# A change to a kernel

A Trainium2 kernel in raw Bass. Each change is traced through the code before it is run; then its result is given, and at the end why.

## The inputs

From the reference program:

~~~python
D_MODEL = 1024
BATCH = 1
SEQ = 512
DEPTH = 2
DEC_BATCH = 8
DEC_SEQ = 16
PAST_LEN = 1024
CHUNK = 64
N_HEADS = 16
HEAD_DIM = D_MODEL // N_HEADS
SB_BLOCK = 128
POOL_WINDOWS = (2, 4, 8, 16)
N_POOL_GROUPS = len(POOL_WINDOWS)
POOL_GROUP = D_MODEL // N_POOL_GROUPS
POOL_MAX = max(POOL_WINDOWS)
D_FF = ((8 * D_MODEL // 3 + 255) // 256) * 256
PLE_DIM = 256
N_POOL = (DEPTH + 1) // 2
N_SB = DEPTH // 2
ALPHA = (2.0 * DEPTH) ** 0.25
BETA = (8.0 * DEPTH) ** -0.25
LN_EPS = 1e-5
SB_SCALE = 1.0 / math.sqrt(HEAD_DIM)
kernel_name = "streaming_pool_stickbreak_hybrid"
_drawn_inputs = setup_inputs
def setup_inputs(seed: int = 0) -> dict:
    key = jax.random.key(seed)
    ks = jax.random.split(key, 20)
    nrm = jax.random.normal
    f32 = jnp.float32
    return {
        "x_prompt": nrm(ks[0], (BATCH, SEQ, D_MODEL), f32),
        "x_sample": nrm(ks[1], (DEC_BATCH, DEC_SEQ, D_MODEL), f32),
        "cache_k": nrm(ks[2], (N_SB, DEC_BATCH, PAST_LEN, N_HEADS, HEAD_DIM), f32),
        "cache_v": nrm(ks[3], (N_SB, DEC_BATCH, PAST_LEN, N_HEADS, HEAD_DIM), f32),
        "state_pool": nrm(ks[4], (N_POOL, DEC_BATCH, POOL_MAX - 1, D_MODEL), f32),
        "p_prompt": nrm(ks[5], (DEPTH, BATCH, SEQ, PLE_DIM), f32),
        "p_sample": nrm(ks[6], (DEPTH, DEC_BATCH, DEC_SEQ, PLE_DIM), f32),
        "ln_g": 1.0 + 0.02 * nrm(ks[7], (DEPTH, 4, D_MODEL), f32),
        "ln_b": 0.02 * nrm(ks[8], (DEPTH, 4, D_MODEL), f32),
        "ffn_w1": nrm(ks[9], (DEPTH, 2, D_MODEL, D_FF), f32) * D_MODEL ** -0.5,
        "ffn_w3": nrm(ks[10], (DEPTH, 2, D_MODEL, D_FF), f32) * D_MODEL ** -0.5,
        "ffn_w2": nrm(ks[11], (DEPTH, 2, D_FF, D_MODEL), f32) * (D_FF ** -0.5 * BETA),
        "pool_w": nrm(ks[12], (N_POOL, N_POOL_GROUPS, POOL_GROUP, POOL_GROUP), f32) * (POOL_GROUP ** -0.5 * BETA),
        "pool_scale": 1.0 + 0.02 * nrm(ks[13], (N_POOL, D_MODEL), f32),
        "sb_w_in": nrm(ks[14], (N_SB, D_MODEL, 3 * D_MODEL), f32) * D_MODEL ** -0.5,
        "sb_w_out": nrm(ks[15], (N_SB, D_MODEL, D_MODEL), f32) * (D_MODEL ** -0.5 * BETA),
        "ple_w_gate": nrm(ks[16], (DEPTH, D_MODEL, D_MODEL), f32) * D_MODEL ** -0.5,
        "ple_b_gate": 0.02 * nrm(ks[17], (DEPTH, D_MODEL), f32),
        "ple_w_proj": nrm(ks[18], (DEPTH, PLE_DIM, D_MODEL), f32) * (PLE_DIM ** -0.5 * BETA),
    }
def setup_inputs(seed=0):
    import zlib
    import numpy as np
    out = dict(_drawn_inputs(seed))
    spreads = {}
    factors = {'pool_scale': 23.673, 'ple_b_gate': 27.28}
    for name, (base, spread) in spreads.items():
        noise = np.random.default_rng([zlib.crc32(name.encode()), seed]).standard_normal(out[name].shape)
        drawn = base * np.exp(spread * noise) if base else spread * noise
        out[name] = __import__('jax').numpy.asarray(drawn.astype(out[name].dtype))
    for name, factor in factors.items():
        out[name] = (out[name] * factor).astype(out[name].dtype)
    return out
~~~

## The kernel

This version passes the check below. Parts that the changes do not touch are left out, as marked.

~~~python
from contextlib import ExitStack
import concourse.bass as bass
from concourse import mybir
P = 128
D_MODEL = 1024
SEQ = 512
DEPTH = 2
DEC_BATCH = 8
DEC_SEQ = 16
PAST = 1024
HEADS = 16
HEAD_DIM = D_MODEL // HEADS
WINDOWS = (2, 4, 8, 16)
PREV = max(WINDOWS) - 1
# ... lines 15 to 20 left out
TOKENS = SEQ + DEC_BATCH * DEC_SEQ
TILES = TOKENS // P
PROMPT_TILES = SEQ // P
HALF = TOKENS // 2
# ... lines 25 to 27 left out
PAIRS = HEADS // 2
SLOT = 12
EXT = PREV + SEQ + DEC_BATCH * (PREV + DEC_SEQ)
SEG = PREV + DEC_SEQ
KEY_BLOCKS = PAST // P
F32 = mybir.dt.float32
F32R = mybir.dt.float32r
I32 = mybir.dt.int32
# ... lines 36 to 49 stand in the diff
        self.n, self.half, self.pairs, self.then = n, half, pairs, then
        self.base = {}
        self.landed = 0
        self.after = None
def plan_stages():
    stages = []
    def add(kind, chunks=(0, 0), **more):
# ... lines 57 to 62 left out
    for layer in range(DEPTH):
        pool = layer % 2 == 0
        last = layer == DEPTH - 1
# ... lines 66 to 85 left out
        after = [s for s in stages[stages.index(st) + 1:] if s.chunks[0]]
        st.after = after[0].chunks if after else None
# ... lines 88 to 118 left out
def streaming_trunk(nc, x_prompt, x_sample, cache_k, cache_v, state_pool, p_prompt, p_sample, ln_g, ln_b, ffn_w1,
# ... lines 120 to 125 left out
    with ExitStack() as ctx:
        def sb(name, shape, dt=F32):
            return ctx.enter_context(nc.sbuf_tensor(name, shape, dt))
        def sem(name):
            return ctx.enter_context(nc.semaphore(name))
# ... lines 131 to 133 left out
        w_hi = sb("w_hi", [P, 2, SLOT, P], F32R)
        w_lo = sb("w_lo", [P, 2, SLOT, P], F32R)
        act = sb("act", [P, TOKENS])
        ident = sb("ident", [P, P])
        ident_r = sb("ident_r", [P, P], F32R)
        neg_tri = sb("neg_tri", [P, P])
        neg_ones = sb("neg_ones", [P, P])
        mask_f = sb("mask_f", [P, 2, P])
# ... lines 142 to 148 stand in the diff
        rstd = sb("rstd", [P, TILES])
        gate_b = sb("gate_b", [P, DEPTH, DC])
# ... lines 151 to 157 stand in the diff
        def place(where, name, shape, dt=F32, at=None):
            nbytes = 4
            for n in shape[1:]:
                nbytes *= n
            start = used.get(where.name, 0) if at is None else at
            used[where.name] = start + nbytes
            assert used[where.name] <= sizes[where.name], (name, used[where.name], sizes[where.name])
            base = nc.lookup_mls(where.name).memorylocations[0].addr
            return nc.alloc_sbuf_tensor_at(name, shape, dt, offset=base + start)
# ... lines 167 to 170 left out
        win = [place(at_xt, f"win{n}", [P, EXT + 1]) for n in range(2)]
        g_b = place(at_gb, "g_b", [P, D_MODEL])
        b_b = place(at_gb, "b_b", [P, D_MODEL])
        q_t = place(at_gb, "q_t", [P, TOKENS], at=0)
        k_t = place(at_gb, "k_t", [P, TOKENS])
        k_tok = place(at_gb, "k_tok", [P, TILES, P])
        h_hi = place(at_arena, "h_hi", [P, FH, TOKENS], F32R)
        h_lo = place(at_arena, "h_lo", [P, FH, TOKENS], F32R)
# ... lines 179 to 194 stand in the diff
        const_step = sem("const_step")
        const_r = sem("const_r")
        x_loaded = sem("x_loaded")
# ... lines 198 to 231 left out
        k_loaded = [sem("k_loaded0"), sem("k_loaded1")]
        v_loaded = [sem("v_loaded0"), sem("v_loaded1")]
        aux_full = [sem("aux_full_a"), sem("aux_full_v")]
        aux_free = [sem("aux_free_a"), sem("aux_free_v")]
        q_blk_zero = sem("q_blk_zero")
        q_blk_done = sem("q_blk_done")
        z_full = sem("z_full")
# ... lines 239 to 245 stand in the diff
        ot_act = sem("ot_act")
        ot_dve = sem("ot_dve")
        kv_stored = sem("kv_stored")
# ... lines 249 to 252 left out
        def block_source(st, s, i):
# ... lines 254 to 269 left out
            col = bass.ds(i * P, P)
# ... lines 271 to 285 left out
        kc = cache_k[0].rearrange("b (k p) h d -> p b k (h d)", p=P)
        vc = cache_v[0].rearrange("b (k p) h d -> p b k (h d)", p=P)
        def attend_pool(pool, st):
            after(pool, evac_dve, st.base["evac_dve"])
            pool.memset(q_blk[:], 0.0).then_inc(q_blk_zero, 1)
            k_out = new_k_prompt[0, 0].rearrange("(t p) h d -> p t (h d)", p=P)
            v_out = new_v_prompt[0, 0].rearrange("(t p) h d -> p t (h d)", p=P)
            ks_out = new_k_sample[0].rearrange("b s h d -> (b s) (h d)")
# ... lines 294 to 318 stand in the diff
            b = st.base
            def mm(out, w, xx, start=False):
# ... lines 321 to 328 stand in the diff
                aux_wait(i, 1)
                for n, (s, chunks) in enumerate(parts):
                    for half in range(2):
                        ins = products(s, chunks, moving(xt_hi), moving(xt_lo), (6, 7), first=(n == 0),
                                       last=(n == len(parts) - 1), only=(half,))
                        if n == len(parts) - 1:
                            ins.then_inc(aux_full[half], 1)
            def project_q(i):
                uses[:] = [0, 0]
                pe.wait_ge(w_split, b["w"] + 2 * i + 1)
                project(i, [(0, [(c, c) for c in range(8)])])
            def project_v(i):
                pe.wait_ge(w_split, b["w"] + 2 * i + 2)
                project(i, [(0, [(8 + c, c) for c in range(4)]), (1, [(c, 4 + c) for c in range(4)])])
            def project_k(i):
# ... lines 344 to 350 stand in the diff
                ins.then_inc(aux_full[0], 1)
                aux_wait(i, 1)
                pe.transpose(ps[:, 7, 0:P], src[:, SEQ:], ident[:]).then_inc(aux_full[1], 1)
# ... lines 354 to 367 stand in the diff
                    z = ps[:, u % 4, :]
                    if UNITS[u][0] == "p":
                        _, h, part = UNITS[u]
                        rows = slice(HEAD_DIM * h, HEAD_DIM * (h + 1))
                        blocks = {0: [(3, 0, 0), (2, P, 0), (4, 3 * P, 1)], 1: [(1, 0, 0)], 2: [(0, 0, 0)]}[part]
                        first = True
                        for kb, at, mask in blocks:
                            stop = TOKENS if kb == 4 else SEQ
                            n = stop - kb * P
                            mm(z[:, at:at + n], k_t[rows, kb * P:(kb + 1) * P], q_t[rows, kb * P:stop], start=first)
                            ins = mm(z[:, at:at + P], ident_r[:], mask_r[:, mask, :])
                            first = False
                    else:
# ... lines 381 to 399 stand in the diff
                        ins = mm(z[:, 0:n], neg_tri[:], sp[:, at:at + n])
                        kb3, kb2, kb1 = sp[:, 0:P], sp[:, P:3 * P], sp[:, 512:896]
                        later = {0: [(2 * P, 3 * P, kb3)], 1: [(P, 3 * P, kb2), (2 * P, 3 * P, kb3)],
                                 2: [(P, 4 * P, kb1), (2 * P, 4 * P, kb2), (3 * P, 4 * P, kb3)]}[part]
                        for lo, hi, src in later:
# ... lines 405 to 419 stand in the diff
                    if UNITS[u][0] == "p":
                        _, h, part = UNITS[u]
                        rows = slice(HEAD_DIM * h, HEAD_DIM * (h + 1))
                        v = lambda kb: v_tok[:, kb, rows]
                        if part == 0:
                            mm(ps[rows, 4, 3 * P:4 * P], v(3), w[:, 0:P], start=True)
                            mm(ps[rows, 4, 2 * P:4 * P], v(2), w[:, P:3 * P])
                            ins = mm(ps[rows, 5, 0:P], v(4), w[:, 3 * P:4 * P], start=True)
                        elif part == 1:
                            ins = mm(ps[rows, 4, P:4 * P], v(1), w[:, 0:3 * P])
                        else:
                            ins = mm(ps[rows, 4, :], v(0), w)
# ... lines 432 to 459 stand in the diff
            project_q(0)
            project_v(0)
            project_k(0)
            to_tokens(0, v_t, 2)
            to_tokens(0, k_t, 3)
            pair_of_heads(0, False, False)
            with pe.Fori(1, PAIRS - 1) as i:
# ... lines 467 to 470 left out
        def _(sp):
            for t in range(PROMPT_TILES):
                sp.dma_start(x[:, t, :], xp[:, t, :]).then_inc(x_loaded, 16)
            sp.dma_start(x[:, PROMPT_TILES, :], xs).then_inc(x_loaded, 16)
            def load_blocks(st, i, wait=True):
                for s in range(2):
                    if wait:
                        sp.wait_ge(w_split, st.base["w"] + 2 * i + s - 1)
                    for c0, n, src in block_source(st, s, i):
                        sp.dma_start(w_raw[:, s, c0:c0 + n, :], src).then_inc(w_loaded[s], 16)
# ... lines 481 to 498 stand in the diff
                if st.kind != "attention":
                    if st.base["w"] == 0:
                        load_blocks(st, 0, wait=False)
                    with sp.Fori(1 if st.base["w"] == 0 else 0, iterations(st)) as i:
# ... lines 503 to 516 left out
        def _(pool):
# ... lines 518 to 526 left out
            def load_gb(st):
                for dst, src in ((g_b, ln_g), (b_b, ln_b)):
                    row = src[st.layer, st.n:st.n + 1, :]
                    pool.dma_start(dst[:, :], row.broadcast_to([P, D_MODEL])).then_inc(gb_loaded, 16)
# ... lines 531 to 535 left out
            load_gb(norms[0])
            load_p(0)
            pool.memset(ident[:], 0.0)
# ... lines 539 to 545 stand in the diff
            link(pool.affine_select(out=ident[:], in_=ident[:], compare_op=ALU.not_equal, fill=1.0, base=0,
                                    pattern=[[-1, P]], channel_multiplier=1))
            link(pool.affine_select(out=neg_tri[:], in_=neg_tri[:], compare_op=ALU.is_ge, fill=0.0, base=0,
                                    pattern=[[-1, P]], channel_multiplier=1))
            link(pool.affine_select(out=mask_f[:], in_=mask_f[:], compare_op=ALU.is_gt, fill=MASKED, base=0,
                                    pattern=[[0, 2], [1, P]], channel_multiplier=-1))
            own = mask_f[:, 1, :].rearrange("p (b s) -> p b s", s=DEC_SEQ)
# ... lines 553 to 555 left out
            for st in stages:
# ... lines 557 to 575 left out
                    after(pool, up_full, b["up_full"])
                    pool.dma_start(state_t[:, :], state_pool[0].rearrange("b r d -> (b r) d")).then_inc(state_loaded, 16)
                    pool.memset(ext[:, :, 0:PREV], 0.0).then_inc(ext_zero, 1)
# ... lines 579 to 585 stand in the diff
            pool.wait_ge(pool_stored, 16 * (1 + DEC_BATCH))
            pool.wait_ge(kv_stored, 64 * PAIRS)
            pool.wait_ge(y_stored, 32)
        @block.scalar
        def _(se):
            def cvt(st, n, s, landed_at):
                k = st.chunks[s]
                se.wait_ge(w_loaded[s], landed_at)
                se.activation(w_hi[:, s, 0:k, :], w_raw[:, s, 0:k, :], ACT.Copy).then_inc(w_hi_done, 1)
# ... lines 595 to 601 left out
            first = next(s for s in stages if s.chunks[0])
            for st in stages:
                b = st.base
                if st.kind == "norm":
                    for t in range(TILES + 1):
# ... lines 607 to 609 left out
                        if t >= 1 and st.then != "none":
# ... lines 611 to 614 left out
                            if st.then == "split":
                                se.activation(xt_hi[:, :, n * P:(n + 1) * P],
                                              tile.rearrange("p (c t) -> p c t", t=P), ACT.Copy).then_inc(x_hi_done, 1)
                            elif n < PROMPT_TILES:
                                se.activation(ext[:, :, PREV + n * P:PREV + (n + 1) * P],
                                              tile.rearrange("p (c t) -> p c t", t=P), ACT.Copy).then_inc(x_hi_done, 1)
                            else:
                                for q in range(2):
                                    cc = slice(4 * q, 4 * q + 4)
                                    own = ext[:, cc, PREV + SEQ:].rearrange("p c (b s) -> p c b s", s=SEG)
# ... lines 625 to 631 left out
                elif st.kind == "window":
                    se.wait_ge(state_full, 1)
                    for q in range(2):
                        own = ext[:, 4 * q:4 * q + 4, PREV + SEQ:].rearrange("p c (b s) -> p c b s", s=SEG)
# ... lines 636 to 638 left out
                    for c in range(DC):
                        se.wait_ge(d_done, b["d_done"] + c + 1)
                        se.activation(h_hi[:, c, 0:SEQ], ext[:, c, PREV:PREV + SEQ], ACT.Copy)
                        own = ext[:, c, PREV + SEQ:].rearrange("p (b s) -> p b s", s=SEG)
                        se.activation(h_hi[:, c, SEQ:].rearrange("p (b s) -> p b s", s=DEC_SEQ), own[:, :, PREV:],
                                      ACT.Copy).then_inc(d_hi_done, 1)
                elif st.kind == "ple":
                    for c in range(PLE // P):
                        se.wait_ge(pt_full, b["pt_full"] + c + 1)
                        se.activation(p_hi[:, c, :], ps[:, 4 + 2 * c:6 + 2 * c, :].rearrange("p b n -> p (b n)")[:, 0:TOKENS],
                                      ACT.Copy).then_inc(pt_hi_done, 1)
                elif st.kind == "pair":
                    def pair(i, last):
# ... lines 652 to 657 left out
                        dst = act[:, :].rearrange("p (t n) -> p t n", t=2)
                        if st.what == "ffn":
                            se.activation(dst, gate, ACT.Silu).then_inc(act_done, 1)
                        else:
                            se.activation(dst, gate, ACT.Sigmoid,
                                          bias=gate_b[:, st.layer, bass.ds(i, 1)]).then_inc(act_done, 1)
                        next_cvt(st, i, 0, last)
                        if st.what == "ffn":
                            se.wait_ge(prod_done, b["prod_done"] + i + 1)
                            se.activation(h_hi[:, bass.ds(i, 1), :], act[:, :].rearrange("p (a n) -> p a n", a=1),
                                          ACT.Copy).then_inc(h_hi_done, 1)
# ... lines 669 to 684 left out
                elif st.kind == "tile":
                    def tiles(i, last):
                        for s in range(2):
                            se.wait_ge(acc_full, b["acc_full"] + 2 * i + s + 1)
                            if st.half == 0:
                                src = ps[:, 4 + 2 * s:6 + 2 * s, 0:HALF]
                                dst = y_t[:, bass.ds(2 * i + s, 1), :].rearrange("p a (t n) -> p (a t) n", t=2)
                                if st.what == "pool":
                                    se.activation(dst, src, ACT.Copy, scale=scale_p[:, bass.ds(2 * i + s, 1)]).then_inc(evac_act, 1)
                                else:
                                    se.activation(dst, src, ACT.Copy, scale=0.5 if st.what == "down" else 1.0).then_inc(evac_act, 1)
                            next_cvt(st, i, s, last)
                    if st.what == "pool":
                        se.wait_ge(small_loaded, 32)
                    with se.Fori(0, DC // 2 - 1) as i:
                        tiles(i, False)
# ... lines 701 to 707 stand in the diff
                        se.activation(dst, src, ACT.Copy, scale=scale).then_inc(aux_free[0], 1)
                    def weights(i, u):
                        se.wait_ge(s_full, NU * i + u + 1)
# ... lines 711 to 717 stand in the diff
                                n = cols_of(u)
                                e = e_buf[:, u % 2, 0:n]
                                se.wait_ge(na_done, NU * i + u + 1)
                                se.activation(e, e, ACT.Exp).then_inc(el_done, 1)
                                se.wait_ge(el_done, 2 * (NU * i + u) + 1)
# ... lines 723 to 743 stand in the diff
                            aux(i + 1, 4, k_tok[:, 0:4, :], tiled=True)
                    se.preload_act_table_set("natural_log_exp_and_others")
                    aux(0, 0, q_t[:, 0:HALF], SCALE, HALF)
                    aux(0, 1, v_t[:, 0:HALF], 1.0, HALF)
                    aux(0, 2, k_t[:, 0:HALF], 1.0, HALF)
                    aux(0, 3, v_tok[:, 0:4, :], tiled=True)
                    aux(0, 4, k_tok[:, 0:4, :], tiled=True)
# ... lines 751 to 753 left out
                    se.wait_ge(ot_dve, PAIRS)
                    for c in range(DC):
                        se.activation(xt_hi[:, c, :], o_t[:, c, :], ACT.Copy).then_inc(x_hi_done, 1)
# ... lines 757 to 759 left out
        def _(ve):
# ... lines 761 to 765 left out
            def cvt(n, s, k):
                ve.wait_ge(w_hi_done, n + 1)
                ve.tensor_tensor(w_lo[:, s, 0:k, :], w_raw[:, s, 0:k, :], w_hi[:, s, 0:k, :].bitcast(F32),
                                 ALU.subtract).then_inc(w_split, 1)
# ... lines 770 to 774 left out
            first = next(s for s in stages if s.chunks[0])
# ... lines 776 to 778 left out
            for st in stages:
                b = st.base
                if st.kind == "norm":
# ... lines 782 to 792 left out
                    def normalise(t):
# ... lines 794 to 799 left out
                        ve.scalar_tensor_tensor(x[:, t, :], x[:, t, :], rstd[:, t:t + 1], b_b[:, :],
                                                ALU.mult, ALU.add).then_inc(x_norm, 1)
                    def low(t):
# ... lines 803 to 805 left out
                        ve.tensor_tensor(xt_lo[:, :, cols],
                                         ps[:, bank:bank + 2, :].rearrange("p b (c t) -> p (b c) t", t=P),
                                         xt_hi[:, :, cols].bitcast(F32), ALU.subtract).then_inc(x_lo_done, 1)
                    if st.what == "norm" and stages[stages.index(st) - 1].kind == "tile" and st.n == 1 and st.layer == 0:
                        ve.wait_ge(pool_stored, 16 * (1 + DEC_BATCH))
# ... lines 811 to 820 left out
                elif st.kind == "window":
# ... lines 822 to 824 left out
                    def window(c):
# ... lines 826 to 837 left out
                        ve.scalar_tensor_tensor(ext[:, c, PREV:], src[:, PREV:EXT], 1.0 / w, ext[:, c, PREV:],
                                                ALU.mult, ALU.subtract).then_inc(d_done, 1)
                    def low(c):
# ... lines 841 to 843 left out
                        own = ext[:, c, PREV + SEQ:].rearrange("p (b s) -> p b s", s=SEG)
                        ve.tensor_tensor(h_lo[:, c, SEQ:].rearrange("p (b s) -> p b s", s=DEC_SEQ), own[:, :, PREV:],
                                         h_hi[:, c, SEQ:].bitcast(F32).rearrange("p (b s) -> p b s", s=DEC_SEQ),
                                         ALU.subtract).then_inc(d_lo_done, 1)
# ... lines 848 to 852 left out
                elif st.kind == "ple":
                    for c in range(PLE // P):
                        ve.wait_ge(pt_hi_done, b["pt_hi"] + c + 1)
                        ve.tensor_tensor(p_lo[:, c, :], ps[:, 4 + 2 * c:6 + 2 * c, :].rearrange("p b n -> p (b n)")[:, 0:TOKENS],
                                         p_hi[:, c, :].bitcast(F32), ALU.subtract).then_inc(pt_lo_done, 1)
                elif st.kind == "pair":
                    def pair(i, last):
# ... lines 860 to 864 left out
                        if st.what == "ffn":
                            ve.tensor_tensor(gate, gate, up, ALU.mult).then_inc(prod_done, 1)
                            ve.wait_ge(h_hi_done, b["h_hi"] + i + 1)
                            ve.tensor_tensor(h_lo[:, bass.ds(i, 1), :], act[:, :].rearrange("p (a n) -> p a n", a=1),
                                             h_hi[:, bass.ds(i, 1), :].bitcast(F32), ALU.subtract).then_inc(h_lo_done, 1)
# ... lines 870 to 876 left out
                elif st.kind == "tile":
                    def tiles(i, last):
                        for s in range(2):
                            if st.half == 1:
                                ve.wait_ge(acc_full, b["acc_full"] + 2 * i + s + 1)
                                dst = y_t[:, bass.ds(2 * i + s, 1), :].rearrange("p a (t n) -> p (a t) n", t=2)
                                ve.scalar_tensor_tensor(dst, ps[:, 4 + 2 * s:6 + 2 * s, 0:HALF], 0.5, dst,
                                                        ALU.mult, ALU.add).then_inc(evac_dve, 1)
                            next_cvt(st, i, s, last)
                    if st.half == 1:
                        after(ve, evac_act, b["evac_act"])
                    with ve.Fori(0, DC // 2 - 1) as i:
                        tiles(i, False)
# ... lines 890 to 896 stand in the diff
                        if scale:
                            ve.tensor_scalar(dst, src, scale, None, ALU.mult).then_inc(aux_free[1], 1)
                        else:
# ... lines 900 to 906 stand in the diff
                                           q_t[rows, SEQ:].rearrange("p (b s) -> p b s", s=DEC_SEQ)).then_inc(q_blk_done, 1)
                    def evac_tokens(i):
                        aux(i, 3, v_tok[:, 4, :], None, P)
                        aux(i, 4, k_tok[:, 4, :], None, P)
                    def pair_of_heads(i, last):
                        def neg_abs(u):
                            n = cols_of(u)
                            ve.wait_ge(z_full, NU * i + u + 1)
                            if u >= 2:
# ... lines 916 to 943 stand in the diff
                            evac_q(i + 1)
# ... lines 945 to 950 stand in the diff
                            past = ps[rows, 5, P:P + 2 * P].rearrange("p (b h s) -> p b h s", h=2, s=DEC_SEQ)[:, :, h, :]
                            ins = ve.tensor_tensor(dst, dst, past, ALU.add)
                        ins.then_inc(ot_dve, 1)
                        ve.wait_ge(kv_stored, 64 * i + 64)
                        if not last:
# ... lines 956 to 964 left out
                    for c in range(DC):
                        ve.wait_ge(x_hi_done, b["x_hi"] + c + 1)
                        ve.tensor_tensor(xt_lo[:, c, :], o_t[:, c, :], xt_hi[:, c, :].bitcast(F32),
                                         ALU.subtract).then_inc(x_lo_done, 1)
# ... lines 969 to 971 left out
        def _(pe):
# ... lines 973 to 986 left out
            for st in stages:
# ... lines 988 to 1034 left out
                elif st.kind == "pair":
# ... lines 1036 to 1038 left out
                    def pair(i, begun):
# ... lines 1040 to 1046 left out
                        own = (xt_hi, xt_lo) if st.what == "ffn" else (p_hi, p_lo)
                        products(1, same(st.chunks[1]), moving(own[0]), moving(own[1]), (2, 3)).then_inc(up_full, 1)
# ... lines 1049 to 1105 left out
~~~

## The check

Each version is built for the chip and then run in the instruction-level simulator with its race detector on. The run must end, and the outputs must be finite and agree with the reference within bounds. A version can fail by a data race, a semaphore race, a deadlock, NaN or inf, wrong values, a read of memory that it has not written, or a refusal by the build. The simulator fills memory that was never written with NaN and refuses most reads of bytes that still belong to an earlier tile.

## Change 1, to the kernel above

~~~diff
--- before.py
+++ after.py
@@ -36,14 +36,17 @@
 SIGN = -(1 << 31)
 ALU = mybir.AluOpType
 ACT = mybir.ActivationFunctionType
-UNITS = [("p", 0, 0), ("p", 1, 0), ("s", 0), ("p", 0, 1), ("s", 1), ("p", 1, 1), ("s", 2), ("p", 0, 2), ("s", 3),
-         ("p", 1, 2)]
+UNITS = [("p", 0, 0), ("p", 1, 0), ("p", 0, 1), ("s", 0), ("p", 1, 1), ("s", 1), ("p", 0, 2), ("s", 2), ("p", 1, 2),
+         ("s", 3)]
 NU = len(UNITS)
 SAMPLE_AT = [u for u, unit in enumerate(UNITS) if unit[0] == "s"]
 PART_AT = (0, 512, 896)
 PART_COLS = (512, 384, 512)
-AUX = 13
-RSTEPS = KEY_BLOCKS + 1
+SB = 4
+AUX = (13, 14)
+TOTALS_USE = 7
+def keys_uses(which, su):
+    return 5 + 2 * (su + 1) + (1 if which == 1 and su else 0)
 class Stage:
     def __init__(self, kind, chunks=(0, 0), what="", layer=0, n=0, half=0, pairs=0, then=""):
         self.kind, self.chunks, self.what, self.layer = kind, chunks, what, layer
@@ -142,7 +145,7 @@
         mask_r = sb("mask_r", [P, 2, P], F32R)
         rcp = sb("rcp", [P, PREV])
         eps = sb("eps", [P, 1])
-        zero = sb("zero", [P, 2, DEC_SEQ])
+        one = sb("one", [P, 1])
         stats = sb("stats", [P, TILES, 12])
         mv = sb("mv", [P, TILES, 2])
         std = sb("std", [P, TILES])
@@ -151,7 +154,7 @@
         scale_p = sb("scale_p", [P, DC])
         at_xt = ctx.enter_context(nc.sbuf_tensor("region_xt", [P, 2 * DC * TOKENS], F32))
         at_gb = ctx.enter_context(nc.sbuf_tensor("region_gb", [P, 2 * D_MODEL], F32))
-        arena_bytes = 76288
+        arena_bytes = 76320
         at_arena = ctx.enter_context(nc.sbuf_tensor("region_arena", [P, arena_bytes // 4], F32))
         sizes = {at_xt.name: 8 * DC * TOKENS, at_gb.name: 8 * D_MODEL, at_arena.name: arena_bytes}
         used = {}
@@ -179,16 +182,19 @@
         p_tok = place(at_arena, "p_tok", [P, TILES, PLE])
         p_hi = place(at_arena, "p_hi", [P, PLE // P, TOKENS], F32R)
         p_lo = place(at_arena, "p_lo", [P, PLE // P, TOKENS], F32R)
-        k_raw = place(at_arena, "k_raw", [P, 2, 2, KEY_BLOCKS, P], at=0)
-        v_raw = place(at_arena, "v_raw", [P, 2, 2, KEY_BLOCKS, P])
-        kc_t = place(at_arena, "kc_t", [P, 2, KEY_BLOCKS, P])
+        k_raw = place(at_arena, "k_raw", [P, 2, SB, SB, P], at=0)
+        v_raw = place(at_arena, "v_raw", [P, 2, SB, SB, P])
+        kc_t = place(at_arena, "kc_t", [P, SB, SB, P])
         sp_p = place(at_arena, "sp_p", [P, 2, sum(PART_COLS)])
-        sp_s = place(at_arena, "sp_s", [P, 2, 2, KEY_BLOCKS, 2, DEC_SEQ])
-        r_sum = place(at_arena, "r_sum", [P, 2, 2, KEY_BLOCKS, 2, DEC_SEQ])
+        relu_s = place(at_arena, "relu_s", [P, 2, 512])
+        s_sum = place(at_arena, "s_sum", [P, 2, 512])
+        total = place(at_arena, "total", [P, 8])
         e_buf = place(at_arena, "e_buf", [P, 2, 512])
         wt = place(at_arena, "wt", [P, 3, 512])
         q_blk = place(at_arena, "q_blk", [P, DEC_BATCH, 2, DEC_SEQ])
         v_tok = place(at_arena, "v_tok", [P, TILES, P])
+        own_sp = place(at_arena, "own_sp", [P, DEC_BATCH, 2, DEC_SEQ])
+        o_past = place(at_arena, "o_past", [P, 2, P])
         v_t = act
         o_t = y_t
         ps = ctx.enter_context(nc.psum_tensor("ps", [P, 8, 512], F32))
@@ -239,7 +245,12 @@
         na_done = sem("na_done")
         el_done = sem("el_done")
         sp_done = sem("sp_done")
-        r_step = sem("r_step")
+        own_copied = sem("own_copied")
+        relu_done = sem("relu_done")
+        arg_done = sem("arg_done")
+        w_rows_done = sem("w_rows_done")
+        past_saved = sem("past_saved")
+        past_full = sem("past_full")
         s_full = sem("s_full")
         wt_done = sem("wt_done")
         pv_done = sem("pv_done")
@@ -294,25 +305,12 @@
             vs_out = new_v_sample[0].rearrange("b s h d -> (b s) (h d)")
             with pool.Fori(0, PAIRS) as i:
                 col = bass.ds(i * P, P)
-                pool.wait_ge(aux_free[0], AUX * i + 5)
-                pool.wait_ge(aux_free[1], AUX * i + 5)
+                pool.wait_ge(aux_free[0], AUX[0] * i + 5)
+                pool.wait_ge(aux_free[1], AUX[1] * i + 5)
                 pool.dma_start(k_out[:, :, col], k_tok[:, 0:PROMPT_TILES, :]).then_inc(kv_stored, 16)
                 pool.dma_start(ks_out[:, col], k_tok[:, PROMPT_TILES, :]).then_inc(kv_stored, 16)
                 pool.dma_start(v_out[:, :, col], v_tok[:, 0:PROMPT_TILES, :]).then_inc(kv_stored, 16)
                 pool.dma_start(vs_out[:, col], v_tok[:, PROMPT_TILES, :]).then_inc(kv_stored, 16)
-                for su in range(4):
-                    slot = su % 2
-                    at = i * 4 * RSTEPS + su * RSTEPS
-                    pool.wait_ge(sp_done, NU * i + SAMPLE_AT[su] + 1)
-                    for h in range(2):
-                        own = sp_p[:, h, 384 + 2 * su * DEC_SEQ:384 + 2 * (su + 1) * DEC_SEQ]
-                        pool.tensor_tensor(r_sum[:, slot, :, KEY_BLOCKS - 1, h, :],
-                                           own.rearrange("p (b s) -> p b s", s=DEC_SEQ), zero[:, :, :],
-                                           ALU.add).then_inc(r_step, 1)
-                    for n, kb in enumerate(range(KEY_BLOCKS - 2, -1, -1)):
-                        pool.wait_ge(r_step, at + 2 + n)
-                        pool.tensor_tensor(r_sum[:, slot, :, kb], r_sum[:, slot, :, kb + 1],
-                                           sp_s[:, slot, :, kb + 1], ALU.add).then_inc(r_step, 1)
         def cols_of(u):
             return PART_COLS[UNITS[u][2]] if UNITS[u][0] == "p" else 512
         def attend(pe, st, products, moving):
@@ -321,8 +319,8 @@
                 return pe.matmul(out, w, xx, start=start, stop=True, skip_group_check=True)
             uses = [0, 0]
             def aux_wait(i, which):
-                if not isinstance(i, int) or AUX * i + uses[which]:
-                    pe.wait_ge(aux_free[which], AUX * i + uses[which])
+                if not isinstance(i, int) or AUX[which] * i + uses[which]:
+                    pe.wait_ge(aux_free[which], AUX[which] * i + uses[which])
                 uses[which] += 1
             def project(i, parts):
                 aux_wait(i, 0)
@@ -344,7 +342,7 @@
                 project(i, [(1, [(4 + c, c) for c in range(8)])])
             def to_tokens(i, src, evacuated):
                 for which in range(2):
-                    pe.wait_ge(aux_free[which], AUX * i + evacuated)
+                    pe.wait_ge(aux_free[which], AUX[which] * i + evacuated)
                 aux_wait(i, 0)
                 for t in range(PROMPT_TILES):
                     ins = pe.transpose(ps[:, 6, t * P:(t + 1) * P], src[:, t * P:(t + 1) * P], ident[:])
@@ -354,14 +352,21 @@
             def pair_of_heads(i, begun, last):
                 def cached_keys(su):
                     slot = su % 2
-                    pe.wait_ge(k_loaded[slot], 64 * i + 32 * (su // 2) + 32)
-                    for b2 in range(2):
-                        for which in range(2):
-                            aux_wait(i, which)
-                            for j in range(4):
-                                ins = pe.transpose(ps[:, 6 + which, j * P:(j + 1) * P],
-                                                   k_raw[:, slot, b2, 4 * which + j, :], ident[:])
-                            ins.then_inc(aux_full[which], 1)
+                    pe.wait_ge(k_loaded[slot], 128 * i + 64 * (su // 2) + 64)
+                    for j in range(SB):
+                        which = j % 2
+                        aux_wait(i, which)
+                        for kb in range(SB):
+                            ins = pe.transpose(ps[:, 6 + which, kb * P:(kb + 1) * P], k_raw[:, slot, j, kb, :], ident[:])
+                        ins.then_inc(aux_full[which], 1)
+                def own_totals():
+                    pe.wait_ge(own_copied, 2 * i + 2)
+                    aux_wait(i, 1)
+                    for b8 in range(DEC_BATCH):
+                        g, j = divmod(b8, SB)
+                        ins = mm(ps[32 * j:32 * (j + 1), 7, g:g + 1],
+                                 own_sp[:, b8].rearrange("p h s -> p (h s)"), one[:, 0:1], start=True)
+                    ins.then_inc(aux_full[1], 1)
                 def scores(u):
                     if u >= 4:
                         pe.wait_ge(wt_done, NU * i + u - 3)
@@ -381,19 +386,16 @@
                         su = UNITS[u][1]
                         pe.wait_ge(q_blk_done, 2 * i + 2)
                         for which in range(2):
-                            pe.wait_ge(aux_free[which], AUX * i + 5 + 2 * su + 2)
-                        first = True
-                        for b2 in range(2):
-                            for kb in range(KEY_BLOCKS):
-                                at = (b2 * KEY_BLOCKS + kb) * 2 * DEC_SEQ
-                                ins = mm(z[:, at:at + 2 * DEC_SEQ], kc_t[:, b2, kb, :],
-                                         q_blk[:, 2 * su + b2].rearrange("p h s -> p (h s)"), start=first)
-                                first = False
+                            pe.wait_ge(aux_free[which], AUX[which] * i + keys_uses(which, su))
+                        for j in range(SB):
+                            ins = mm(ps[32 * j:32 * (j + 1), u % 4, :],
+                                     q_blk[:, SB * (su // 2) + j].rearrange("p h s -> p (h s)"),
+                                     kc_t[:, j].rearrange("p k n -> p (k n)"), start=True)
                     ins.then_inc(z_full, 1)
                 def suffix(u):
-                    pe.wait_ge(sp_done, NU * i + u + 1)
                     z = ps[:, u % 4, :]
                     if UNITS[u][0] == "p":
+                        pe.wait_ge(sp_done, NU * i + u + 1)
                         _, h, part = UNITS[u]
                         sp = sp_p[:, h, :]
                         at, n = PART_AT[part], PART_COLS[part]
@@ -405,15 +407,15 @@
                             ins = mm(z[:, lo:hi], neg_ones[:], src)
                     else:
                         su = UNITS[u][1]
-                        mm(z, neg_tri[:], sp_s[:, su % 2].rearrange("p b k h s -> p (b k h s)"))
-                        pe.wait_ge(r_step, i * 4 * RSTEPS + (su + 1) * RSTEPS)
-                        ins = mm(z, neg_ones[:], r_sum[:, su % 2].rearrange("p b k h s -> p (b k h s)"))
+                        pe.wait_ge(w_rows_done, 4 * i + su + 1)
+                        for kb in range(SB):
+                            ins = pe.transpose(z[:, kb * P:(kb + 1) * P], relu_s[:, su % 2, kb * P:(kb + 1) * P], ident[:])
                     ins.then_inc(s_full, 1)
                 def values(u):
                     pe.wait_ge(wt_done, NU * i + u + 1)
                     if u == 0:
                         for which in range(2):
-                            pe.wait_ge(aux_free[which], AUX * i + 4)
+                            pe.wait_ge(aux_free[which], AUX[which] * i + 4)
                         if begun:
                             pe.wait_ge(ot_dve, i)
                     w = wt[:, u % 3, :]
@@ -432,28 +434,34 @@
                     else:
                         su = UNITS[u][1]
                         slot = su % 2
-                        pe.wait_ge(v_loaded[slot], 64 * i + 32 * (su // 2) + 32)
-                        for b2 in range(2):
-                            out = ps[:, 5, P + (2 * su + b2) * 2 * DEC_SEQ:P + (2 * su + b2 + 1) * 2 * DEC_SEQ]
-                            for kb in range(KEY_BLOCKS):
-                                at = (b2 * KEY_BLOCKS + kb) * 2 * DEC_SEQ
-                                ins = mm(out, v_raw[:, slot, b2, kb, :], w[:, at:at + 2 * DEC_SEQ])
+                        pe.wait_ge(v_loaded[slot], 128 * i + 64 * (su // 2) + 64)
+                        at = (1 + su // 2) * P
+                        for kb in range(SB):
+                            for j in range(SB):
+                                ins = mm(ps[32 * j:32 * (j + 1), 5, at:at + P], w[:, kb * P + 32 * j:kb * P + 32 * (j + 1)],
+                                         v_raw[:, slot, j, kb, :])
                     ins.then_inc(pv_done, 1)
-                fill = {NU - 1: project_q, NU: project_v, NU + 1: project_k}
+                fill = {NU - 1: project_q, NU + 1: project_v, NU + 3: project_k}
                 for u in range(NU + 4):
                     if u < NU:
                         if u == 0:
                             for which in range(2):
-                                pe.wait_ge(aux_free[which], AUX * i + 3)
+                                pe.wait_ge(aux_free[which], AUX[which] * i + 3)
                         scores(u)
                     if u + 1 in SAMPLE_AT:
                         cached_keys(SAMPLE_AT.index(u + 1))
+                    if u == 3:
+                        own_totals()
                     if 2 <= u < NU + 2:
                         suffix(u - 2)
                     if u >= 4:
                         values(u - 4)
                     if u in fill and not last:
                         fill[u](i + 1)
+                pe.wait_ge(past_saved, i + 1)
+                for g in range(2):
+                    ins = pe.transpose(ps[:, 5, (1 + g) * P:(2 + g) * P], o_past[:, g, :], ident[:])
+                ins.then_inc(past_full, 1)
                 if not last:
                     to_tokens(i + 1, v_t, 2)
                     to_tokens(i + 1, k_t, 3)
@@ -481,18 +489,19 @@
             def load_cache(i, su):
                 col = bass.ds(i * P, P)
                 slot = su % 2
+                blocks = slice(SB, 2 * SB) if su % 2 == 0 else slice(0, SB)
                 if su >= 2:
-                    sp.wait_ge(aux_full[1], AUX * i + 5 + 2 * (su - 1))
+                    sp.wait_ge(aux_full[1], AUX[1] * i + keys_uses(1, su - 2))
                 elif not isinstance(i, int) or i:
-                    sp.wait_ge(aux_full[1], AUX * i - AUX + 5 + 2 * (su + 3))
-                for b in range(2):
-                    sp.dma_start(k_raw[:, slot, b], kc[:, 2 * su + b, :, col]).then_inc(k_loaded[slot], 16)
+                    sp.wait_ge(aux_full[1], AUX[1] * i - AUX[1] + keys_uses(1, su + 2))
+                for j in range(SB):
+                    sp.dma_start(k_raw[:, slot, j], kc[:, SB * (su // 2) + j, blocks, col]).then_inc(k_loaded[slot], 16)
                 if su >= 2:
                     sp.wait_ge(pv_done, NU * i + SAMPLE_AT[su - 2] + 1)
                 elif not isinstance(i, int) or i:
                     sp.wait_ge(pv_done, NU * i - NU + SAMPLE_AT[su + 2] + 1)
-                for b in range(2):
-                    sp.dma_start(v_raw[:, slot, b], vc[:, 2 * su + b, :, col]).then_inc(v_loaded[slot], 16)
+                for j in range(SB):
+                    sp.dma_start(v_raw[:, slot, j], vc[:, SB * (su // 2) + j, blocks, col]).then_inc(v_loaded[slot], 16)
             for st in stages:
                 if not st.chunks[0]:
                     continue
@@ -539,7 +548,7 @@
             pool.memset(neg_tri[:], -1.0)
             pool.memset(neg_ones[:], -1.0)
             pool.memset(eps[:], EPS)
-            pool.memset(zero[:], 0.0)
+            pool.memset(one[:], 1.0)
             for t in range(PREV):
                 pool.memset(rcp[:, t:t + 1], 1.0 / (t + 1))
             link(pool.memset(mask_f[:], 0.0))
@@ -579,7 +588,6 @@
                 if st.kind == "attention":
                     attend_pool(pool, st)
                     pool.wait_ge(kv_stored, 64 * PAIRS)
-                    pool.wait_ge(r_step, 4 * RSTEPS * PAIRS)
                     pool.wait_ge(ot_dve, PAIRS)
                     load_gb(norms[norm_index])
                     load_p(1)
@@ -701,7 +709,7 @@
                     tiles(DC // 2 - 1, True)
                 elif st.kind == "attention":
                     def aux(i, m, dst, scale=1.0, cols=512, tiled=False):
-                        se.wait_ge(aux_full[0], AUX * i + m + 1)
+                        se.wait_ge(aux_full[0], AUX[0] * i + m + 1)
                         src = ps[:, 6, 0:cols]
                         if tiled:
                             src = src.rearrange("p (t n) -> p t n", n=P)
@@ -711,7 +719,8 @@
                         if u >= 3:
                             se.wait_ge(pv_done, NU * i + u - 2)
                         n = cols_of(u)
-                        se.activation(wt[:, u % 3, 0:n], ps[:, u % 4, 0:n], ACT.Exp).then_inc(wt_done, 1)
+                        func = ACT.Exp if UNITS[u][0] == "p" else ACT.Copy
+                        se.activation(wt[:, u % 3, 0:n], ps[:, u % 4, 0:n], func).then_inc(wt_done, 1)
                     def pair_of_heads(i, last):
                         for u in range(NU + 2):
                             if u < NU:
@@ -723,21 +732,27 @@
                                 se.activation(e, e, ACT.Ln, bias=1.0).then_inc(el_done, 1)
                             if u + 1 in SAMPLE_AT:
                                 su = SAMPLE_AT.index(u + 1)
-                                for b2 in range(2):
-                                    aux(i, 5 + 2 * su + b2, kc_t[:, b2, 0:4, :], tiled=True)
+                                for j in (0, 2):
+                                    aux(i, 5 + 2 * su + j // 2, kc_t[:, j], tiled=True)
+                            if u - 1 in SAMPLE_AT:
+                                su = SAMPLE_AT.index(u - 1)
+                                se.wait_ge(arg_done, 4 * i + su + 1)
+                                se.activation(relu_s[:, su % 2, :], relu_s[:, su % 2, :], ACT.Exp).then_inc(w_rows_done, 1)
                             if u >= 2:
                                 weights(i, u - 2)
                             if u in (2, 4) and not last:
                                 next_cvt(st, i, u // 2 - 1, last)
                             if u == NU - 1 and not last:
                                 aux(i + 1, 0, q_t[:, 0:HALF], SCALE, HALF)
-                            if u == NU and not last:
-                                aux(i + 1, 1, v_t[:, 0:HALF], 1.0, HALF)
+                        if not last:
+                            aux(i + 1, 1, v_t[:, 0:HALF], 1.0, HALF)
+                        se.wait_ge(pv_done, NU * i + NU)
+                        se.activation(o_past[:, :, :], ps[:, 5, P:3 * P].rearrange("p (g n) -> p g n", g=2),
+                                      ACT.Copy).then_inc(past_saved, 1)
+                        se.activation(o_t[:, bass.ds(i, 1), 0:SEQ], ps[:, 4:5, :], ACT.Copy)
+                        se.activation(o_t[:, bass.ds(i, 1), SEQ:], ps[:, 5:6, 0:P], ACT.Copy).then_inc(ot_act, 1)
                         if not last:
                             aux(i + 1, 2, k_t[:, 0:HALF], 1.0, HALF)
-                        se.wait_ge(pv_done, NU * i + NU)
-                        se.activation(o_t[:, bass.ds(i, 1), 0:SEQ], ps[:, 4:5, :], ACT.Copy)
-                        se.activation(o_t[:, bass.ds(i, 1), SEQ:], ps[:, 5:6, 0:P], ACT.Copy).then_inc(ot_act, 1)
                         se.wait_ge(kv_stored, 64 * i + 64)
                         if not last:
                             aux(i + 1, 3, v_tok[:, 0:4, :], tiled=True)
@@ -890,7 +905,7 @@
                     tiles(DC // 2 - 1, True)
                 elif st.kind == "attention":
                     def aux(i, m, dst, scale=None, cols=512, tiled=False):
-                        ve.wait_ge(aux_full[1], AUX * i + m + 1)
+                        ve.wait_ge(aux_full[1], AUX[1] * i + m + 1)
                         src = ps[:, 7, 0:cols]
                         if tiled:
                             src = src.rearrange("p (t n) -> p t n", n=P)
@@ -900,7 +915,7 @@
                             ve.tensor_copy(dst, src).then_inc(aux_free[1], 1)
                     def evac_q(i):
                         aux(i, 0, q_t[:, HALF:], SCALE, HALF)
-                        ve.wait_ge(aux_free[1], AUX * i + 1)
+                        ve.wait_ge(aux_free[1], AUX[1] * i + 1)
                         for h in range(2):
                             rows = slice(HEAD_DIM * h, HEAD_DIM * (h + 1))
                             ve.tensor_copy(q_blk[rows, :, h, :],
@@ -916,28 +931,54 @@
                                 ve.wait_ge(sp_done, NU * i + u - 1)
                             ve.tensor_scalar(e_buf[:, u % 2, 0:n].bitcast(I32), ps[:, u % 4, 0:n].bitcast(I32), SIGN, None,
                                              ALU.bitwise_or).then_inc(na_done, 1)
+                            if UNITS[u][0] == "s":
+                                su = UNITS[u][1]
+                                if su >= 2:
+                                    ve.wait_ge(s_full, NU * i + SAMPLE_AT[su - 2] + 1)
+                                ve.tensor_scalar(relu_s[:, su % 2, :], ps[:, u % 4, :], 0.0, None,
+                                                 ALU.max).then_inc(relu_done, 1)
                         def softplus(u):
                             n = cols_of(u)
                             ve.wait_ge(el_done, 2 * (NU * i + u) + 2)
-                            if UNITS[u][0] == "p":
-                                at = PART_AT[UNITS[u][2]]
-                                dst = sp_p[:, UNITS[u][1], at:at + n]
-                            else:
-                                su = UNITS[u][1]
-                                if su >= 2:
-                                    ve.wait_ge(s_full, NU * i + SAMPLE_AT[su - 2] + 1)
-                                dst = sp_s[:, su % 2].rearrange("p b k h s -> p (b k h s)")
+                            at = PART_AT[UNITS[u][2]]
+                            dst = sp_p[:, UNITS[u][1], at:at + n]
                             ve.scalar_tensor_tensor(dst, ps[:, u % 4, 0:n], 0.0, e_buf[:, u % 2, 0:n],
                                                     ALU.max, ALU.add).then_inc(sp_done, 1)
+                            if u == 1:
+                                ve.wait_ge(sp_done, NU * i + 2)
+                                for h in range(2):
+                                    ve.tensor_copy(own_sp[:, :, h, :],
+                                                   sp_p[:, h, 3 * P:4 * P].rearrange("p (b s) -> p b s", s=DEC_SEQ)
+                                                   ).then_inc(own_copied, 1)
+                        def suffix(u):
+                            su = UNITS[u][1]
+                            slot = su % 2
+                            ve.wait_ge(el_done, 2 * (NU * i + u) + 2)
+                            ve.wait_ge(relu_done, 4 * i + su + 1)
+                            if su == 0:
+                                ve.wait_ge(aux_free[1], AUX[1] * i + TOTALS_USE + 1)
+                            else:
+                                ve.wait_ge(arg_done, 4 * i + su)
+                            start = s_sum[:, 0, 0:1] if slot else total[:, su // 2:su // 2 + 1]
+                            ve.tensor_tensor_scan(s_sum[:, slot, ::-1], e_buf[:, u % 2, ::-1], relu_s[:, slot, ::-1], start,
+                                                  ALU.add, ALU.add).then_inc(sp_done, 1)
+                            ve.wait_ge(sp_done, NU * i + u + 1)
+                            ve.tensor_tensor(relu_s[:, slot, :], ps[:, u % 4, :], s_sum[:, slot, :],
+                                             ALU.subtract).then_inc(arg_done, 1)
                         neg_abs(0)
                         for u in range(NU):
                             if u + 1 in SAMPLE_AT:
                                 su = SAMPLE_AT.index(u + 1)
-                                for b2 in range(2):
-                                    aux(i, 5 + 2 * su + b2, kc_t[:, b2, 4:8, :], tiled=True)
+                                for j in (1, 3):
+                                    aux(i, keys_uses(1, su) - 2 + j // 2, kc_t[:, j], tiled=True)
+                            if u == 3:
+                                aux(i, TOTALS_USE, total[:, 0:2], None, 2)
                             if u + 1 < NU:
                                 neg_abs(u + 1)
-                            softplus(u)
+                            if UNITS[u][0] == "p":
+                                softplus(u)
+                            else:
+                                suffix(u)
                             if u in (2, 4) and not last:
                                 next_cvt(st, i, u // 2 - 1, last)
                         if not last:
@@ -945,6 +986,7 @@
                             aux(i + 1, 1, v_t[:, HALF:], None, HALF)
                             aux(i + 1, 2, k_t[:, HALF:], None, HALF)
                         ve.wait_ge(ot_act, i + 1)
+                        ve.wait_ge(past_full, i + 1)
                         for h in range(2):
                             rows = slice(HEAD_DIM * h, HEAD_DIM * (h + 1))
                             dst = o_t[rows, bass.ds(i, 1), SEQ:].rearrange("p a (b s) -> p (a b) s", s=DEC_SEQ)
~~~

### Trace

1. The hunks in order.
- `UNITS` reordered, `SAMPLE_AT` = [3, 5, 7, 9]; `SB` = 4, `AUX` = (13, 14), `TOTALS_USE` = 7, `keys_uses`.
- `zero` becomes `one` [P, 1]; arena +32 bytes.
- Arena: `k_raw`, `v_raw`, `kc_t` reshaped; `relu_s`, `s_sum`, `total`, `own_sp`, `o_past` new.
- Six new semaphores; `r_step` and the pool `r_sum` loop removed, with its `sp_done` and `r_step` waits.
- PE: `cached_keys`, `own_totals` (bank 7), sample scores, suffix transposes and values by quadrant, `fill` moved, final transposes into bank 5.
- SP: four batches per load, half of the key blocks.
- ACT: `kc_t` 0 and 2, Exp on `relu_s`, Copy for sample weights, `o_past`.
- DVE: `relu_s`, `own_sp`, scan, `total`, `past_full` wait.

2. Arena bytes per partition: `k_raw` 16384, `v_raw` 16384, `kc_t` 8192, `sp_p` 11264, `relu_s` 4096, `s_sum` 4096, `total` 32, `e_buf` 4096, `wt` 6144, `q_blk` 1024, `v_tok` 2560, `own_sp` 1024, `o_past` 1024. The sum is 76320, equal to `arena_bytes`. The total over all SBUF tensors cannot be formed; growth is 32 bytes.

3. Counts on bank 6 and bank 7. Bank 6: five uses from the projections and `to_tokens`, then 2 per `cached_keys`, 13 in all. Bank 7 uses, from zero: 0 to 4, su 0 takes 5 and 6, `own_totals` takes 7, su 1 takes 8 and 9, su 2 10 and 11, su 3 12 and 13: 14 in all. `keys_uses(1, su)` = 7, 10, 12, 14 matches, and DVE's index `keys_uses(1, su) - 2 + j // 2` gives 5,6 / 8,9 / 10,11 / 12,13. PE order at u = 3 is `scores(3)`, `own_totals`; `cached_keys(1)` comes at u = 4. DVE order is u = 2 (5, 6), u = 3 (7), u = 4 (8, 9). The orders agree. Each slot takes 64 per load and two loads per pair: 128·i + 64·(su//2) + 64 is right.

4. Does `cached_keys(1)` overwrite `kc_t` under `scores(3)`? The copies wait on `aux_full`, raised by transposes that follow `scores(3)` on PE. The Trainium skill, "TensorE: Matmul & The Clock Gate", states that matmuls start and end in program order. That increment closes it. SP reloads `k_raw` after `aux_full[1]` reaches `keys_uses(1, su - 2)`, the j = 3 group, last of the four.

5. Deadlock around `own_totals`? PE at u = 3 needs `own_copied` ≥ 2, raised in DVE `softplus(1)`, which needs only `scores(0..2)` and ACT's Ln of unit 1. DVE's `aux(i, 7)` at u = 3 follows. `neg_abs(4)` needs `scores(4)`, which needs `wt_done` ≥ 1 from ACT u = 2. ACT u = 4 waits `na_done` 5, then `arg_done` 1 from `suffix(3)`, needing `el_done` 8, already raised. PE `suffix(3)` at u = 5 then gets `w_rows_done`. At the end: ACT `aux(i+1, 1)` needs `project_v` at PE u = 11; `values(9)` at u = 13; `project_k` waits `aux_free[0]` 13(i+1)+2, given by that aux; `past_saved` follows `pv_done` 10. No cycle appears.

6. First writes. `total[:, 0:2]` is copied from `ps[:, 7, 0:2]`, whose four quadrants × two columns are all written. `s_sum[:, 0, 0:1]` is read at su 1 after `arg_done` ≥ 1, behind the scan of su 0. `one` is set among the constants; the chain that publishes them is partly left out. `total` is rewritten in pair i+1 only after `aux_full[1]`, behind the previous pair's scans through `sp_done` and `arg_done`.

7. Written-bits in bank 7: the `start=True` for g = 1 clears the bits of quadrant j, not the data of column 0, and nothing accumulates afterwards. In bank 5, `values(0)` and `values(1)` clear quadrants 0-1 and 2-3 with `start=True` before `values(3)`, so kb = 0 overwrites columns 128 to 255 and kb 1 to 3 and su 1 add. Bits left by the previous pair's transposes are cleared the same way. Output partitions start at 0, 32, 64, 96, legal column tiles.

8. Reuse of `relu_s` and the score bank. `neg_abs(7)` writes slot 0 after `s_full` ≥ 4, the transposes of su 0. The transposes overwrite `ps[:, 3]` after `w_rows_done`, behind `arg_done`, the last DVE read. For pair i+1, su 0 has no such wait, but `z_full` for unit 3 comes from PE after the earlier transposes. `e_buf` is rewritten by `neg_abs(u+2)` after `sp_done` ≥ u+1, which the scan raises. The ACT Exp on `e_buf` and the DVE `max` touch different memory.

9. Bank 5 at the end of a pair. ACT issues three copies in a row:
- A: `o_past` from `ps[:, 5, P:3 * P]`, `.then_inc(past_saved, 1)`;
- B: `o_t[..., 0:SEQ]` from `ps[:, 4:5, :]`;
- C: `o_t[..., SEQ:]` from `ps[:, 5:6, 0:P]`, `.then_inc(ot_act, 1)`.

PE does `pe.wait_ge(past_saved, i + 1)` and then `pe.transpose(ps[:, 5, (1 + g) * P:(2 + g) * P], o_past[:, g, :], ident[:])`. Is C ordered against these writes? `past_saved` fires after A only. PE's earlier waits are `wt_done`, `aux_free[0]` ≤ 13(i+1)+2 (ACT's aux before A) and `aux_free[1]`, whose DVE aux calls stand before `ve.wait_ge(ot_act, ...)`. None lies behind C. In the other direction C waits only on `pv_done` ≥ 10, raised before the transposes. So PE writes columns 128 to 383 of bank 5 on all partitions while ACT may read columns 0 to 127 of bank 5 on all partitions. The Trainium skill, "PSUM — Partial Sum Buffer", states that two engines on one bank and quadrant collide even at disjoint columns, and that the guard must go by bank. This pair is unordered from pair 0 on.

10. The remainder. DVE reads `past` after both `ot_act` and `past_full`. The transposed layout has rows (h d) and columns (b, h, s), matching the `rearrange` with `h=2`. `values(0)` of the next pair waits `ot_dve` before touching banks 4 and 5. `o_past` is rewritten only after the next `pv_done` 10, behind the transposes on PE. The arithmetic holds: the reversed inclusive scan starts from the own-token total on blocks 4 to 7 and continues from `s_sum[:, 0, 0:1]` on blocks 0 to 3, as SP loads them. On whether a reversed scan operand is accepted, the Trainium skill does not say; both its SBUF inputs start at partition 0.

11. Weighing. Space, counts and written-bits close, and no cycle was found. The missing order in step 9 is present in the printed lines on every schedule, first at the end of pair 0. A refusal of the scan would come earlier but rests on nothing shown. The forecast is a bank conflict in bank 5 between the PE transposes and ACT's copy C, reported as a data race.

Verdict before the run: it fails with a data race (chance of passing: 30 in 100).

### Result

The version failed with a data race.

~~~text
PsumBankConflict: PSUM bank conflict (core 0): PE WRITE(ps) and the earlier Activation READ(ps) both use PSUM bank 5, partitions 0-31, and nothing orders them: the earlier instruction is Activation instruction #508 and engine PE is only synchronized with Activation instructions through #506.
Prior Instruction I-1932 : ACT Activation out=[dt.float32@y_t_set:R[Activation_tmp_1930][[5120, 128], [1, 128]]] in=[dt.float32@ps_set+2560:[[4096, 128], [1, 128]], 0, 1, 0] func=ActivationFunctionType.Copy  update:S[ot_act]++1
Current Instruction I-8012 :  PE Matmult wait:S[past_saved]>=1 out=[dt.float32@ps_set+2688:[[4096, 128], [1, 128]]] in=[dt.float32@ident_set:[[128, 128], [1, 128]], dt.float32@o_past_77_set:[[256, 128], [1, 128]]] start_tensor_calc=True stop_tensor_calc=True is_transpose=True tile_size=(128, 128) tile_position=(0, 0) 
~~~

## Trying a fix

Step 9 found this fault. Activation #508, incrementing `ot_act`, is its copy C from bank 5; PE's I-8012, a transpose waiting only `S[past_saved]>=1`, is synchronized through #506, copy A. The repair must put PE's bank 5 writes behind C, at the `past_saved` wait.

~~~diff
--- before.py
+++ after.py
@@ -460,4 +460,5 @@
                         fill[u](i + 1)
                 pe.wait_ge(past_saved, i + 1)
+                pe.wait_ge(ot_act, i + 1)
                 for g in range(2):
                     ins = pe.transpose(ps[:, 5, (1 + g) * P:(2 + g) * P], o_past[:, g, :], ident[:])
~~~

`ot_act` rises once per pair, after copy C, so `i + 1` puts both transposes behind every bank 5 read by Activation. No cycle follows: C needs `pv_done` 10 and the aux of `project_v`, both earlier on PE; `aux(i + 1, 2)` comes after C. DVE still waits for `past_full`. The next counts come after the next pair's values. The remaining risk is a later race or a wrong value that the first stop hid, which the printed counts and layouts do not suggest. Chance of passing: 85 in 100.

The patched version passed the check.

The pass confirms that a PE wait for `ot_act` closes the conflict of step 9, that no deadlock follows and that no second fault was hidden from the check; the patched version was not run on a chip. The patch cures the fault and keeps the whole change. It gives up the overlap of the two transposes with copies B and C. The order of the three copies on ACT is another place to mend.

## Why change 1 failed

The rule that decides the case comes from the Trainium skill, "PSUM — Partial Sum Buffer": two engines must not use one bank and quadrant unordered, whatever the columns. In the kernel before the change the same read was safe because PE next wrote bank 5 in `values(0)`, after `pe.wait_ge(ot_dve, i)`, which lies behind `ot_act`.

On a chip (not run) the same skill page gives a `PSUM_COLLISION` error and wrong read data if the two accesses overlap in time.

The trace in hindsight. Step 9 decided it. Step 2's "growth is 32 bytes" holds for the arena alone: `zero` (128 bytes per partition) gives way to `one` (4 bytes), so the total over all SBUF tensors does not grow by 32. Step 9's list of PE's earlier waits is not complete: in a pair PE also waits for `w_split`, `k_loaded`, `v_loaded`, `q_blk_done`, `sp_done`, `own_copied` and `w_rows_done`, and from pair 1 on for `ot_dve` of the previous pair. In the printed lines none of these lies behind copy C of the same pair, so the conclusion of step 9 stands. The pass of the patched version, which keeps the scan and `one`, settles for the simulator the two open doubts: the reversed `tensor_tensor_scan` operands of step 10 are accepted, and `one`, whose publishing chain step 6 marked as partly left out, is written in time. It also bears out the counts (13, 14), that the arena needs no more than 76320 bytes, and the arithmetic. The trace named no second fault, and the check found none.

To carry over. When a change adds a PE write into a PSUM bank that another engine evacuates in several copies, check that PE's waits, directly or through another engine, put the write behind every earlier copy that reads that bank in the quadrants written, not only behind the copy whose data PE consumes. Disjoint columns do not protect it; different quadrants or banks do.
